# A change to a kernel

A Trainium2 kernel in raw Bass for eight cores. Each change is traced through the code before it is run; then its result is given, and at the end why.

## The inputs

From the reference program:

~~~python
D_MODEL = 1024
BATCH = 8
SEQ = 2048
DEPTH = 1
DEC_BATCH = 128
DEC_SEQ = 8
PAST_LEN = 16384
MIX_W = D_MODEL
LRU_W = MIX_W // 2
LRU_HEADS = 8
LRU_HD = LRU_W // LRU_HEADS
LRU_C = 8.0
CONV_W = 4
POOL_W = MIX_W - LRU_W
POOL_WINDOWS = (2, 4, 8, 16)
POOL_GROUPS = len(POOL_WINDOWS)
POOL_GW = POOL_W // POOL_GROUPS
POOL_BUF = max(POOL_WINDOWS) - 1
D_FF = ((8 * D_MODEL // 3 + 127) // 128) * 128
FFN_CONV_W = 3
EPS = 1e-6
def setup_inputs(seed: int = 0) -> dict:
    key = jax.random.key(seed)
    ks = iter(jax.random.split(key, 40))
    f32 = jnp.float32
    def nrm(shape, s):
        return jax.random.normal(next(ks), shape, f32) * s
    L = DEPTH
    a0 = jax.random.uniform(next(ks), (L, LRU_W), f32, 0.9, 0.999)
    s = a0 ** (1.0 / LRU_C)
    lam = jnp.log(s) - jnp.log1p(-s)
    return {
        "x_prompt": nrm((BATCH, SEQ, D_MODEL), 1.0),
        "x_sample": nrm((DEC_BATCH, DEC_SEQ, D_MODEL), 1.0),
        "c_prompt": nrm((BATCH, D_MODEL), 1.0),
        "c_sample": nrm((DEC_BATCH, D_MODEL), 1.0),
        "state_conv": nrm((L, DEC_BATCH, CONV_W - 1, LRU_W), 1.0),
        "state_lru": nrm((L, DEC_BATCH, LRU_W), 0.5),
        "state_pool": nrm((L, DEC_BATCH, POOL_BUF, POOL_W), 1.0),
        "state_ffn_conv": nrm((L, DEC_BATCH, FFN_CONV_W - 1, 2 * D_FF), 1.0),
        "w_ada": nrm((L, D_MODEL, 6 * D_MODEL), D_MODEL ** -0.5),
        "b_ada": nrm((L, 6 * D_MODEL), 0.01),
        "g_pre1": 1.0 + nrm((L, D_MODEL), 0.1),
        "w_in": nrm((L, D_MODEL, 2 * LRU_W + POOL_W), D_MODEL ** -0.5),
        "w_conv": nrm((L, CONV_W, LRU_W), CONV_W ** -0.5),
        "b_conv": nrm((L, LRU_W), 0.01),
        "w_a": nrm((L, LRU_HEADS, LRU_HD, LRU_HD), LRU_HD ** -0.5),
        "b_a": nrm((L, LRU_W), 0.01),
        "w_i": nrm((L, LRU_HEADS, LRU_HD, LRU_HD), LRU_HD ** -0.5),
        "b_i": nrm((L, LRU_W), 0.01),
        "lam": lam,
        "w_pool": nrm((L, POOL_GROUPS, POOL_GW, POOL_GW), POOL_GW ** -0.5),
        "pool_scale": 1.0 + nrm((L, POOL_W), 0.1),
        "w_out": nrm((L, LRU_W + POOL_W, D_MODEL), (LRU_W + POOL_W) ** -0.5),
        "g_post1": 1.0 + nrm((L, D_MODEL), 0.1),
        "g_pre2": 1.0 + nrm((L, D_MODEL), 0.1),
        "w_up": nrm((L, D_MODEL, 2 * D_FF), D_MODEL ** -0.5),
        "w_fconv": nrm((L, FFN_CONV_W, 2 * D_FF), FFN_CONV_W ** -0.5),
        "b_fconv": nrm((L, 2 * D_FF), 0.01),
        "w_down": nrm((L, D_FF, D_MODEL), D_FF ** -0.5),
        "g_post2": 1.0 + nrm((L, D_MODEL), 0.1),
    }
~~~

## The kernel

This version passes the check below. Parts that the changes do not touch are left out, as marked.

~~~python
import numpy as np
from contextlib import ExitStack
import concourse.bass as bass
import concourse.mybir as mybir
from concourse.bass_utils import run_bass_kernel_spmd
F32 = mybir.dt.float32
BF16 = mybir.dt.bfloat16
AF = mybir.ActivationFunctionType
ALU = mybir.AluOpType
NCORES = 8
D = 1024
SEQ = 2048
DFF = 2816
NJ = 22
TM = 512
NPT = SEQ // TM
NT = NPT + 1
NS = 17
# ... lines 19 to 21 left out
HC = 2 + SEQ + 160
# ... lines 23 to 25 left out
C_CT, C_ID, C_OH, NC_ = 0, 136, 264, 392
V_CONV, V_GATE, V_PSC, V_FFN, V_G, V_BADA, V_INVC, NV = 0, 24, 40, 44, 220, 252, 300, 360
SC, SL, SP_, PC, PL, PP, NSM = 0, 192, 256, 1216, 1228, 1232, 1292
# ... lines 29 to 31 left out
class Need:
# ... lines 33 to 35 left out
    def __call__(self, sem, v):
        if v > self.got.get(sem.name, 0):
            self.got[sem.name] = v
            self.eng.wait_ge(sem, v)
class Step:
    def __init__(self, sem):
        self.sem = sem
        self.n = 0
    def inc(self, ins):
        ins.then_inc(self.sem, 1)
        self.n += 1
        return self.n
# ... lines 48 to 54 left out
TURN = {key: n + 1 for n, key in enumerate(key for k in range(-1, NT + 1) for key in turns(k))}
def build_nc():
    nc = bass.Bass("TRN2", target_bir_lowering=False)
    def din(name, shape, dt=F32):
        return nc.dram_tensor(name, list(shape), dt, kind="ExternalInput").ap()
    def dout(name, shape, dt=F32):
        return nc.dram_tensor(name, list(shape), dt, kind="ExternalOutput").ap()
# ... lines 62 to 64 left out
    vecs_d = din("vecs", [128, NV])
# ... lines 66 to 83 left out
    with ExitStack() as st:
        def at(name, off, shape, dt=F32):
            return nc.alloc_sbuf_tensor_at("sb_" + name, list(shape), dt, offset=BASE + off)
        def sem(name):
            return st.enter_context(nc.semaphore(name))
        vecs = at("vecs", 0, [128, NV])
        dvec = at("dvec", 1440, [128, 32])
        stats = at("stats", 1568, [128, 72])
        identb = at("identb", 1856, [128, 128], BF16)
        stM = at("stM", 2112, [128, NSM])
        ohP = at("ohP", 7296, [49, 128], BF16)
        ohS = at("ohS", 7552, [49, 128], BF16)
        h2T = at("h2T", 8192, [128, 8, HC], BF16)
        w_in_sb = at("w_in_sb", 43584, [128, 12, 8, 128], BF16)
        w_out_sb = at("w_out_sb", 68160, [128, 8, 1024], BF16)
        wg_sb = at("wg_sb", 84544, [128, 8, 128], BF16)
        wpool_sb = at("wpool_sb", 86592, [128, 4, 128], BF16)
# ... lines 101 to 112 stand in the diff
        mbuf = at("mbuf", 165440, [128, 4, TM])
        xcb = at("xcb", 173632, [128, 2, TM], BF16)
# ... lines 115 to 121 stand in the diff
        stage = at("stage", 8192, [128, 2, 8, 1024], BF16)
        bada = at("bada", 40960, [12, 512])
        lowr = at("lowr", 40960, [49, 1024], BF16)
# ... lines 125 to 130 stand in the diff
        wu = at("wu", 140864, [128, 4, 8, 2, 128], BF16)
        acc = at("acc", 157248, [128, 3, 2, 512])
        stF = at("stF", 169536, [128, 2, NJ, 17, 2])
        NWA = 18
        wdA = at("wdA", 175520, [128, NWA, 1024], BF16)
# ... lines 136 to 139 left out
        ps = st.enter_context(nc.psum_tensor("ps", [128, 8, 512], F32))
        d_vecs, d_cst, d_bada, d_sel, d_stm, d_stf = [sem("d_" + n) for n in ("vecs", "cst", "bada", "sel", "stm", "stf")]
        d_gb = [sem("d_gb%d" % i) for i in range(2)]
        d_ada = [sem("d_ada%d" % i) for i in range(2)]
        d_win = [sem("d_win%d" % i) for i in range(2)]
        d_wg, d_wpool, d_wout = sem("d_wg"), sem("d_wpool"), sem("d_wout")
        d_xn = [sem("d_xn%d" % i) for i in range(2)]
        d_x0 = [sem("d_x0%d" % i) for i in range(2)]
        d_xr = [sem("d_xr%d" % i) for i in range(2)]
        d_x1 = [sem("d_x1%d" % i) for i in range(2)]
        d_ms = [sem("d_ms%d" % i) for i in range(2)]
        d_mS1, d_mG, d_mS2 = sem("d_mS1"), sem("d_mG"), sem("d_mS2")
        d_wu = [sem("d_wu%d" % i) for i in range(4)]
# ... lines 153 to 164 stand in the diff
            return vecs[:, V_CONV + q * 6 + k: V_CONV + q * 6 + k + 1]
        def v_ffn(h, j, k):
            o = V_FFN + (h * NJ + j) * 4 + k
            return vecs[:, o:o + 1]
        def hb_gate(gate, q):
# ... lines 170 to 172 left out
        def stat(base, i, n=1):
            return stats[:, base + i:base + i + n]
        S_N1, S_W, S_N2, S_F = 0, 17, 34, 51
        vg3 = vecs[:, V_GATE:V_GATE + 16].rearrange("p (q k) -> p q k", k=4)
# ... lines 177 to 187 left out
        def sub(k, i):
            return 4 * k + i
        def src_x(k, i):
            return xs if k == NPT else xp[k * TM + i * 128: k * TM + (i + 1) * 128, :]
        def bank2(lo):
            return ps[:, lo:lo + 2, :].rearrange("p a b -> p (a b)")
        def x_rows(k, i):
            if k == 0 and i >= 2:
                return x0b[:, i - 2, :], d_x0[i - 2], 16
            return xn[:, i % 2, :], d_xn[i % 2], 16 * (2 * k + i // 2 if k else 1)
        def t_half(key, h):
            return 2 * (TURN[key] - 1) + h + 1
        def w_bank(k, i):
# ... lines 201 to 206 stand in the diff
        def last_turn(k):
            return 2 * max(TURN[key] for kk in range(-1, k + 1) for key in turns(kk))
        def u_cols(i):
            return (STEP * i, 512) if i < NPT else (STEP * NPT, 170)
        def u_ps(n, h, shift):
            b = ps[:, 2 * (n % 4) + h, :]
# ... lines 213 to 217 left out
            if n % NT < NPT:
                return a[:, 0:STEP]
            return a[:, 0:NMIX].rearrange("p (s w) -> p s w", w=8)
        def u_pair(n):
            r = 2 * (n % 4)
# ... lines 223 to 228 stand in the diff
            need = Need(pe)
            def ada(pi):
                lo = ada_bank(pi)
                need(a_silu, 1)
                need(d_bada, 16)
                need(d_sel, 16)
                need(d_ada[pi % 2], 16 * (pi // 2 + 1))
                if pi >= 2:
# ... lines 237 to 248 stand in the diff
                for half in range(2):
                    ins = pe.matmul(ps[:, half, :], lhsT=onerow[:, :], rhs=rt[0:17, ROWS[pi] % 2, half * 512:(half + 1) * 512], start=True, stop=True)
                ins.then_inc(p_bc, 1)
            def P(k, g):
                N = seqs(k)[0]
                need(d_win[0], 16)
                need(a_T, max(t_half((1, k, i), 1) for i in range(nsub(k))))
                need(v_rw, sub(k - 2, 3) + 1)
# ... lines 257 to 264 stand in the diff
                if q < 2:
                    need(a_P, 4 * k + 2 * q + 2)
                else:
# ... lines 268 to 280 stand in the diff
                for gate in range(2):
                    ins = pe.matmul(ps[:, 6 + gate, 0:N], lhsT=wg_sb[:, 2 * q + gate, :], rhs=xcb[:, q % 2, 0:N], start=True, stop=True)
                ins.then_inc(p_Gt, 1)
            def Z(k, g):
                N = seqs(k)[0]
                need(d_wpool, 16)
                pe.wait_ge(v_pz, 4 * k + g + 1)
                need(a_th, 4 * k + 4)
                if k >= 1:
                    need(v_rw, sub(k - 1, 1) + 1)
                need(a_Z, 4 * k + g - 1)
                pe.matmul(ps[:, 6 + g % 2, 0:N], lhsT=wpool_sb[:, g, :], rhs=pzin[:, g, 0:N], start=True, stop=True).then_inc(p_Z, 1)
            def W(k, i):
                lo = w_bank(k, i)
# ... lines 295 to 297 left out
                if lo == 0:
                    need(a_T, last_turn(k))
                    need(v_ada, 6)
                elif lo == 6:
# ... lines 302 to 304 left out
                for half in range(2):
                    for kk in range(8):
                        ins = pe.matmul(ps[:, lo + half, :], lhsT=mixT[:, kk, i * 128:(i + 1) * 128], rhs=w_out_sb[:, kk, half * 512:(half + 1) * 512],
                                        start=(kk == 0), stop=(kk == 7))
                ins.then_inc(p_W, 1)
            def T(key):
                kind, k, i = key
                n = TURN[key]
                need(a_id, 1)
# ... lines 314 to 320 stand in the diff
                if k == 0 and kind == 1:
                    need(a_bc, 1)
                elif key == (2, NPT, 0):
                    need(v_c, 2)
                else:
                    it = k - 1 if kind == 1 else k + 1
                    if it == 0:
# ... lines 328 to 340 stand in the diff
                c0, N = u_cols(i)
                need(d_wu[j % 4], 16 * (j // 4 + 1))
                need(g_ms, 1)
                need(a_T, t_half((2, min(i, NPT - 1), 3), 1) if i < NPT else 2 * len(TURN))
                if n == 0:
                    need(a_T, t_half((2, NPT - 1, 3), 1))
                if n == 1:
                    need(v_rw, sub(NPT - 1, 3) + 1)
                    need(a_gg, 4 * NT)
                if n == 3:
                    need(v_rw, NS)
                for h in range(2):
                    need(v_c, 2 * (n - 4) + h + 1)
                    if (n - 4) % NT == NPT:
                        need(v_hs, (n - 4) // NT + 1)
                    for kk in range(8):
                        ins = pe.matmul(ps[:, 2 * (n % 4) + h, 0:N], lhsT=wu[:, j % 4, kk, h, :], rhs=h2T[:, kk, c0:c0 + N], start=(kk == 0), stop=(kk == 7))
                    ins.then_inc(p_U, 1)
            def Dn(i):
# ... lines 360 to 362 left out
                if i < 4:
                    n = NU - 4 + i
                    need(v_c, 2 * n + 2)
                    if n % NT == NPT:
                        need(v_hs, n // NT + 1)
                need(v_FS, i - 3)
                for j in range(NJ):
# ... lines 370 to 372 left out
                    for half in range(2):
                        ins = pe.matmul(ps[:, r + half, :], lhsT=fT[:, j, i * 128:(i + 1) * 128], rhs=wd[:, half * 512:(half + 1) * 512],
                                        start=(j == 0), stop=(j == NJ - 1))
                ins.then_inc(p_D, 1)
            ada(0)
            bcast(0)
# ... lines 379 to 388 stand in the diff
                    Q(k, 1)
                    if k == 1:
                        ada(4)
                    gates(k, 0)
                    Q(k, 2)
# ... lines 394 to 397 left out
                    if k == 0:
                        ada(2)
# ... lines 400 to 419 left out
            for n in range(4, NU):
                U(n)
            for i in range(NS):
                Dn(i)
        def act_prog(act):
            need = Need(act)
            ch = Step(a_ch)
            def rstd(base, i, n, c, done):
                act.wait_ge(a_ch, c)
                c = ch.inc(act.activation(out=stat(base, i, n), in_=stat(base, i, n), func=AF.Ln, scale=1.0 / D, bias=EPS))
                act.wait_ge(a_ch, c)
                act.activation(out=stat(base, i, n), in_=stat(base, i, n), func=AF.Exp, scale=-0.5).then_inc(done, 1)
            def norm1(k, i0):
# ... lines 433 to 464 stand in the diff
                if not has(k, i):
                    return
                for h in range(2):
                    act.wait_ge(p_T, t_half(key, h))
                    src = ps[:, h, :].rearrange("p (c t) -> p c t", c=4)
                    if kind == 1:
                        need(p_B, 4 * k)
                        act.copy(out=hT[:, 4 * h:4 * h + 4, i * 128:(i + 1) * 128], in_=src).then_inc(a_T, 1)
                    elif k < NPT:
                        need(p_ada, 6)
                        need(v_ada, 5)
                        c0 = 2 + k * TM + i * 128
                        act.copy(out=h2T[:, 4 * h:4 * h + 4, c0:c0 + 128], in_=src).then_inc(a_T, 1)
                    else:
                        need(g_ms, 1)
                        dst = h2T[:, 4 * h:4 * h + 4, 2 + SEQ:HC].rearrange("p c (s w) -> p c s w", w=10)
                        for c in range(4):
                            ins = act.copy(out=dst[:, c, :, 2:10], in_=src[:, c, :].rearrange("p (s w) -> p s w", w=8))
                        ins.then_inc(a_T, 1)
            def spread(pi, dst):
                act.wait_ge(p_bc, WIDE[pi] + 1)
                act.copy(out=dst[:], in_=bank2(0)).then_inc(a_bc, 1)
            def evP(k, g):
                N, Sq, TS = seqs(k)
                act.wait_ge(p_P, 4 * k + g + 1)
# ... lines 490 to 492 left out
                act.copy(out=pool3(k, g)[:, :, 15:15 + TS], in_=v3(ps[:, 2 + g, 0:N], k)).then_inc(a_P, 1)
            def evQ(k, q):
                N, Sq, TS = seqs(k)
                act.wait_ge(p_X, 4 * k + q + 1)
# ... lines 497 to 502 left out
                act.activation(out=xc[:, q, 0:N], in_=ps[:, b, 0:N], func=AF.Identity, scale=v_conv(q, 3), bias=v_conv(q, 4)).then_inc(a_xc, 1)
                act.wait_ge(p_B, 4 * k + q + 1)
                act.activation(out=gg[:, q, 0:N], in_=ps[:, b + 1, 0:N], func=AF.Gelu_apprx_tanh).then_inc(a_gg, 1)
            def tanh(k, q):
                N = seqs(k)[0]
                act.wait_ge(p_Gt, 4 * k + q + 1)
# ... lines 509 to 511 left out
                act.activation(out=thi[:, q, 0:N], in_=ps[:, 7, 0:N], func=AF.Tanh, scale=0.5, bias=hb_gate(1, q)).then_inc(a_th, 1)
            def decay(k, q):
                if not has(k):
                    return
                N = seqs(k)[0]
                act.wait_ge(a_th, 4 * k + q + 1)
                act.activation(out=thr[:, q, 0:N], in_=thr[:, q, 0:N], func=AF.Exp, scale=hcl(q), bias=hcl(q)).then_inc(a_a, 1)
            def mult(k, p):
                if not has(k):
                    return
                N = seqs(k)[0]
                act.wait_ge(g_a2, 4 * k + 2 * p + 2)
                m = mbuf[:, 2 * p:2 * p + 2, 0:N]
                c = ch.inc(act.activation(out=m, in_=m, func=AF.Ln, scale=-1.0, bias=1.0))
                act.wait_ge(a_ch, c)
                act.activation(out=m, in_=m, func=AF.Exp, scale=0.5, bias=LOGHALF).then_inc(a_em, 1)
            def evZ(k, g):
                N = seqs(k)[0]
                act.wait_ge(p_Z, 4 * k + g + 1)
                need(p_W, sub(k - 1, nsub(max(k - 1, 0)) - 1) + 1)
                act.activation(out=mixT[:, 4 + g, 0:N], in_=ps[:, 6 + g % 2, 0:N], func=AF.Identity, scale=vecs[:, V_PSC + g: V_PSC + g + 1]).then_inc(a_Z, 1)
            def setup():
                act.wait_ge(d_cst, 16)
                act.wait_ge(v_oh, 2)
# ... lines 536 to 541 stand in the diff
                c = ch.inc(act.activation(out=dvec[:, 16:20], in_=vg3[:, :, 2], func=AF.Exp, scale=-1.0))
                act.wait_ge(a_ch, c)
                act.activation(out=dvec[:, 20:24], in_=dvec[:, 16:20], func=AF.Ln, scale=1.0, bias=1.0).then_inc(a_dv, 1)
            def conv0(n):
                j, i = divmod(n, NT)
                for h in range(2):
                    act.wait_ge(p_U, 2 * n + h + 1)
                    need(g_f, n - 2)
                    need(v_hr, 4 * NT)
                    if i == NPT:
                        need(v_hw, j + 1)
                    act.activation(out=u_acc(n, h), in_=u_ps(n, h, 0), func=AF.Identity, scale=v_ffn(h, j, 2), bias=v_ffn(h, j, 3)).then_inc(a_acc, 1)
            def gelu(n):
                act.wait_ge(v_c, 2 * n + 1)
                act.activation(out=u_acc(n, 0), in_=u_acc(n, 0), func=AF.Gelu_apprx_tanh).then_inc(a_gelu, 1)
            def resF(i):
                act.wait_ge(p_D, i + 1)
# ... lines 559 to 565 left out
            act.dma_start(out=xr[0:17, 0, :], in_=gvec_d[0:1, :].to_broadcast([17, D])).then_inc(d_gb[0], 16)
            act.dma_start(out=xr[0:17, 1, :], in_=gvec_d[1:2, :].to_broadcast([17, D])).then_inc(d_gb[1], 16)
# ... lines 568 to 631 left out
            for i in range(NS):
                resF(i)
        def dve_prog(v):
            need = Need(v)
            ch = Step(v_ch)
            def setup():
                v.memset(silu[:], 0.0)
                v.memset(onerow[:], 0.0)
                c = ch.inc(v.memset(ohP[:], 0.0))
                v.wait_ge(v_ch, c)
                v.memset(onerow[0:1, :], 1.0).then_inc(v_oh, 1)
# ... lines 643 to 648 stand in the diff
                v.tensor_scalar(out=dv4[:, 0, :], in0=vg3[:, :, 0], scalar1=0.5, scalar2=None, op0=ALU.mult)
                v.tensor_scalar(out=dv4[:, 1, :], in0=vg3[:, :, 1], scalar1=0.5, scalar2=None, op0=ALU.mult).then_inc(v_dv, 1)
                v.wait_ge(a_dv, 1)
                v.tensor_scalar(out=dv4[:, 3, :], in0=dvec[:, 20:24], scalar1=-4.0, scalar2=None, op0=ALU.mult).then_inc(v_dv, 1)
            def ev_ada(pi):
                v.wait_ge(p_ada, pi + 1)
                lo = ada_bank(pi)
                src = ps[0:17, lo:lo + 2, :].rearrange("p a b -> p (a b)")
                if pi in ROWS:
                    r = ROWS[pi]
                    need(d_ms[r % 2], 16 * (r // 2))
                    if r >= 2:
                        need(p_bc, r - 1)
                    out = rt[0:17, r % 2, :]
                    need(d_gb[r % 2], 16 * (1 + r // 2))
                    if pi in (0, 3):
                        v.scalar_tensor_tensor(out=out, in0=src, scalar=1.0, in1=xr[0:17, r % 2, :], op0=ALU.add, op1=ALU.mult).then_inc(v_ada, 1)
# ... lines 666 to 689 stand in the diff
                W = 15 + TS
# ... lines 691 to 697 stand in the diff
                lo = 16 - w
                for l in range(1, g + 2):
                    sh = 2 ** (l - 1)
                    lo = lo + sh
                    n3 = v3(pAB[:, l % 2, 0:Sq * W], k)
                    c = ch.inc(v.tensor_tensor(out=n3[:, :, lo:W], in0=cur[:, :, lo:W], in1=cur[:, :, lo - sh:W - sh], op=ALU.add))
                    v.wait_ge(v_ch, c)
                    cur = n3
                need(p_Z, 4 * (k - 1) + g + 1)
                ins = v.scalar_tensor_tensor(out=v3(pzin[:, g, 0:N], k), in0=cur[:, :, 15:15 + TS], scalar=1.0 / w, in1=e3[:, :, 15:15 + TS],
                                             op0=ALU.mult, op1=ALU.subtract)
                if k > 0:
                    ins.then_inc(v_pz, 1)
                    return
                c = ch.inc(ins)
                v.wait_ge(v_ch, c)
                p15 = pAB[:, g % 2, 0:15]
                c = ch.inc(v.tensor_tensor(out=p15, in0=cur[:, 0, 15:30], in1=vecs[:, V_INVC + g * 15: V_INVC + (g + 1) * 15], op=ALU.mult))
                v.wait_ge(v_ch, c)
                v.tensor_tensor(out=pzin[:, g, 0:15], in0=p15, in1=e3[:, 0, 15:30], op=ALU.subtract).then_inc(v_pz, 1)
            def conv(k, q):
# ... lines 719 to 724 left out
                v.wait_ge(v_ch, c)
                c = ch.inc(v.scalar_tensor_tensor(out=x3, in0=ev[:, :, 1:1 + TS], scalar=v_conv(q, 1), in1=x3, op0=ALU.mult, op1=ALU.add))
                v.wait_ge(v_ch, c)
                v.scalar_tensor_tensor(out=x3, in0=ev[:, :, 2:2 + TS], scalar=v_conv(q, 2), in1=x3, op0=ALU.mult, op1=ALU.add).then_inc(v_xc, 1)
            def btA(k, q):
                if not has(k):
                    return
                N = seqs(k)[0]
# ... lines 733 to 735 left out
            def btB(k, q):
# ... lines 737 to 741 left out
                if k < NPT:
                    v.tensor_tensor(out=thi[:, q, 0:N], in0=thi[:, q, 0:N], in1=mbuf[:, q, 0:N], op=ALU.mult).then_inc(v_bt, 1)
# ... lines 744 to 749 left out
                v.wait_ge(v_ch, c)
                ch.inc(v.tensor_tensor(out=b3[:, :, 0], in0=b3[:, :, 0], in1=tmp, op=ALU.add))
                v.memset(a3[:, :, 0], 0.0).then_inc(v_bt, 1)
            def scan(k, q):
                if not has(k):
                    return
                N = seqs(k)[0]
                v.wait_ge(v_bt, 4 * k + q + 1)
                need(g_hs, 4 * (k - 1) + q + 1)
                init = stM[:, PL + q:PL + q + 1] if k < NPT else 0.0
                v.tensor_tensor_scan(out=xc[:, q, 0:N], data0=thr[:, q, 0:N], data1=thi[:, q, 0:N], initial=init, op0=ALU.mult, op1=ALU.add).then_inc(v_hr, 1)
            def mix(k, q):
                if not has(k):
                    return
                N = seqs(k)[0]
                v.wait_ge(v_hr, 4 * k + q + 1)
                need(a_gg, 4 * k + q + 1)
                need(p_W, sub(k - 1, nsub(max(k - 1, 0)) - 1) + 1)
                v.tensor_tensor(out=mixT[:, q, 0:N], in0=xc[:, q, 0:N], in1=gg[:, q, 0:N], op=ALU.mult).then_inc(v_mix, 1)
            def resid(k, i):
                if not has(k, i):
                    return
# ... lines 772 to 777 stand in the diff
                v.tensor_tensor(out=xr[:, i % 2, :], in0=rt[:, i % 2, :], in1=xr[:, i % 2, :], op=ALU.add).then_inc(v_x1, 1)
            def n2(k, i):
                if not has(k, i):
                    return
                s = sub(k, i)
# ... lines 783 to 791 stand in the diff
                need(d_stf, 16)
                v.tensor_copy(out=u_pair(n)[:, :, 1:17, 0:2], in_=stF[:, :, j, 1:17, :]).then_inc(v_hw, 1)
            def hsave(n):
                j = n // NT
                need(v_hw, j + 1)
                v.tensor_copy(out=stF[:, :, j, :, :], in_=u_pair(n)[:, :, :, 8:10]).then_inc(v_hs, 1)
            def taps(n):
                j = n // NT
                c = [0, 0]
                for h in range(2):
                    v.wait_ge(a_acc, 2 * n + h + 1)
                    a = u_acc(n, h)
                    c[h] = ch.inc(v.scalar_tensor_tensor(out=a, in0=u_ps(n, h, 1), scalar=v_ffn(h, j, 1), in1=a, op0=ALU.mult, op1=ALU.add))
                for h in range(2):
                    v.wait_ge(v_ch, c[h])
                    a = u_acc(n, h)
                    v.scalar_tensor_tensor(out=a, in0=u_ps(n, h, 2), scalar=v_ffn(h, j, 0), in1=a, op0=ALU.mult, op1=ALU.add).then_inc(v_c, 1)
# ... lines 809 to 814 left out
            def resF(i):
                v.wait_ge(a_rF, i + 1)
                need(d_G2, 32)
                v.scalar_tensor_tensor(out=rt2[:, i % 2, :], in0=bank2(d_bank(i)), scalar=stat(S_F, i), in1=G2[:, i // 16, :], op0=ALU.mult, op1=ALU.mult).then_inc(v_FS, 1)
                v.wait_ge(v_FS, i + 1)
                v.wait_ge(d_xl[i % 4], 16 * (i // 4 + 1))
                v.tensor_tensor(out=x1l[:, i % 4, :], in0=rt2[:, i % 2, :], in1=x1l[:, i % 4, :], op=ALU.add).then_inc(v_F, 1)
            setup()
            ev_ada(0)
            n1(0, 0)
            n1(0, 1)
# ... lines 826 to 831 stand in the diff
                for g in range(4):
                    pool_adds(k, g)
                for q in range(4):
                    conv(k, q)
                    if k == 1 and q == 1:
# ... lines 837 to 874 left out
        def pool_prog(g):
            need = Need(g)
            def ada(pi):
                need(p_ada, pi - 1)
                g.dma_start(out=stage[:, pi % 2], in_=w_ada[PARTS[pi]].rearrange("k p n -> p k n")).then_inc(d_ada[pi % 2], 16)
            def halo_p(k, c):
                need(v_init, 1)
                need(v_pz, 4 * k + c - 1)
                if k < NPT:
                    need(g_tp, 4 * (k - 1) + c + 1)
                    src = stM[:, PP + c * 15: PP + (c + 1) * 15].rearrange("p (s r) -> p s r", s=1)
                else:
                    need(d_stm, 16)
                    need(g_tp, 4 * k + c - 1)
                    src = stM[:, SP_ + c * 240: SP_ + (c + 1) * 240].rearrange("p (s r) -> p s r", r=15)
                g.tensor_copy(out=pool3(k, c)[:, :, 0:15], in_=src).then_inc(g_hp, 1)
            def tail_p(k, c):
                TS = seqs(k)[2]
                g.wait_ge(a_P, 4 * k + c + 1)
                g.wait_ge(g_hp, 4 * k + c + 1)
                if k < NPT:
                    dst = stM[:, PP + c * 15: PP + (c + 1) * 15].rearrange("p (s r) -> p s r", s=1)
                else:
                    dst = stM[:, SP_ + c * 240: SP_ + (c + 1) * 240].rearrange("p (s r) -> p s r", r=15)
                g.tensor_copy(out=dst, in_=pool3(k, c)[:, :, TS:TS + 15]).then_inc(g_tp, 1)
            def halo_c(k, q):
                need(v_init, 1)
                need(v_xc, 4 * k + q - 1)
                if k < NPT:
                    need(g_tc, 4 * (k - 1) + q + 1)
                    src = stM[:, PC + q * 3: PC + q * 3 + 3].rearrange("p (s r) -> p s r", s=1)
                else:
                    need(d_stm, 16)
                    src = stM[:, SC + q * 48: SC + (q + 1) * 48].rearrange("p (s r) -> p s r", r=3)
                g.tensor_copy(out=conv3(k, q)[:, :, 0:3], in_=src).then_inc(g_hc, 1)
            def tail_c(k, q):
                TS = seqs(k)[2]
                g.wait_ge(a_xc, 4 * k + q + 1)
                g.wait_ge(g_hc, 4 * k + q + 1)
                if k < NPT:
                    dst = stM[:, PC + q * 3: PC + q * 3 + 3].rearrange("p (s r) -> p s r", s=1)
                else:
                    dst = stM[:, SC + q * 48: SC + (q + 1) * 48].rearrange("p (s r) -> p s r", r=3)
                g.tensor_copy(out=dst, in_=conv3(k, q)[:, :, TS:TS + 3]).then_inc(g_tc, 1)
            def xcast(k, q):
                N = seqs(k)[0]
# ... lines 921 to 923 left out
            def decay2(k, q):
                if not has(k):
                    return
                N = seqs(k)[0]
# ... lines 928 to 930 left out
            def hstate(k, q):
# ... lines 932 to 936 left out
                else:
                    need(v_bt, 4 * k + q + 1)
                    g.tensor_copy(out=stM[:, SL + q * 16: SL + (q + 1) * 16], in_=xc[:, q, 0:128].rearrange("p (s t) -> p s t", t=8)[:, :, 7]).then_inc(g_hs, 1)
# ... lines 940 to 947 left out
            def f(n):
# ... lines 949 to 951 left out
                g.wait_ge(v_c, 2 * n + 2)
                g.tensor_tensor(out=fT[:, j, c0:c0 + N], in0=acc[:, n % 3, 0, 0:N], in1=acc[:, n % 3, 1, 0:N], op=ALU.mult).then_inc(g_f, 1)
# ... lines 954 to 956 left out
            g.dma_start(out=wi[:, 8192:12288], in_=w_in[:, 8192:12288]).then_inc(d_win[0], 16)
            g.dma_start(out=wi[:, 0:8192], in_=w_in[:, 0:8192]).then_inc(d_win[1], 16)
# ... lines 959 to 963 left out
            for k in range(NT):
                if k == 2:
                    g.wait_ge(p_ada, 6)
                    g.wait_ge(v_ada, 5)
# ... lines 968 to 989 left out
                if k == 0:
                    ada(4)
                if k == 1:
                    ada(5)
                for q in range(4):
                    decay2(k, q)
                for q in range(4):
                    hstate(k, q)
            load_u(0)
            load_u(1)
            load_u(2)
            load_u(3)
            g.wait_ge(d_x1[0], 16 * (2 * NPT + 1))
            g.wait_ge(d_x1[1], 16 * 2 * NPT)
            g.wait_ge(v_n2, NS)
            g.dma_start(out=wdA[:].rearrange("p j n -> p (j n)"), in_=w_down[:, 0:NWA * 1024]).then_inc(d_wdA, 16)
            for n in range(NU):
                f(n)
                if n % NT == NPT and n // NT + 4 < NJ:
                    load_u(n // NT + 4)
                if n == NT * 20 - 1:
                    g.wait_ge(p_U, 2 * NT * 20)
                    g.dma_start(out=wdB[:].rearrange("p j n -> p (j n)"), in_=w_down[:, NWA * 1024:NJ * 1024]).then_inc(d_wdB, 16)
        def sp_prog(sp):
            need = Need(sp)
            def load_xn(k, i):
                if not has(k, i):
                    return
                if k >= 1:
                    need(v_n1, i + 1 if k == 1 and i < 2 else sub(k, i) - 1)
                sp.dma_start(out=xn[:, i % 2, :], in_=src_x(k, i)).then_inc(d_xn[i % 2], 16)
            def load_xr(k, i):
# ... lines 1022 to 1028 left out
                sp.dma_start(out=xr[:, i % 2, :], in_=src_x(k, i)).then_inc(d_xr[i % 2], 16)
            def spill(k, i):
                if not has(k, i):
                    return
                sp.wait_ge(v_x1, sub(k, i) + 1)
                sp.dma_start(out=x1scr[sub(k, i)], in_=xr[:, i % 2, :]).then_inc(d_x1[i % 2], 16)
            def sample_rows(dst, r, done):
                sp.dma_start(out=dst, in_=modscr[r, 1:17, :].unsqueeze(1).to_broadcast([16, 8, D])).then_inc(done, 16)
            def save_mod(pi):
                r = ROWS[pi]
                sp.wait_ge(v_ada, pi + 1)
                sp.dma_start(out=modscr[r], in_=rt[0:17, r % 2, :]).then_inc(d_ms[r % 2], 16)
# ... lines 1041 to 1049 stand in the diff
            load_xn(1, 1)
            save_mod(2)
            load_g(3, 1)
            load_xn(1, 2)
            load_xn(1, 3)
# ... lines 1055 to 1057 left out
            sp.wait_ge(p_ada, 6)
            sp.wait_ge(p_bc, 3)
            sp.dma_start(out=stM[:, 0:PC], in_=stm_in).then_inc(d_stm, 16)
            save_mod(5)
            for k in range(1, NT + 1):
                if k == NPT - 1:
                    sp.wait_ge(v_n1, 4 * NPT)
                    sp.wait_ge(d_ms[0], 32)
                    sp.wait_ge(d_ms[1], 32)
                    sample_rows(SC1[:], 0, d_mS1)
                if k == NT:
                    sp.wait_ge(v_rw, 4 * NPT)
                    sample_rows(G1[:], 1, d_mG)
                    sp.wait_ge(v_n2, 4 * NPT)
# ... lines 1072 to 1084 left out
            sp.wait_ge(v_bt, 4 * NT)
            sp.wait_ge(p_Gt, 4 * NT)
            sp.wait_ge(g_tc, 4 * NT)
            sp.dma_start(out=stF[:].rearrange("p h j s r -> p (h j s r)"), in_=stf_in).then_inc(d_stf, 16)
            sp.wait_ge(g_hs, 4 * NT)
            sp.wait_ge(g_tp, 4 * NT)
            sp.dma_start(out=st_out[:, 0:NSM], in_=stM[:]).then_inc(d_so, 16)
            sp.wait_ge(p_U, 2 * NU)
            sp.dma_start(out=G2[:, 0, :], in_=modscr[3, 0:1, :].to_broadcast([128, D])).then_inc(d_G2, 16)
            sample_rows(G2[:, 1, :], 3, d_G2)
            def load_x1(i):
                if i >= 4:
                    sp.wait_ge(d_y[i % 4], 16 * (i // 4))
# ... lines 1098 to 1100 left out
                sp.dma_start(out=x1l[:, i % 4, :], in_=x1scr[i]).then_inc(d_xl[i % 4], 16)
            for i in range(4):
                load_x1(i)
            sp.wait_ge(v_hs, NJ)
            sp.dma_start(out=st_out[:, NSM:NST], in_=stF[:].rearrange("p h j s r -> p (h j s r)")).then_inc(d_so, 16)
            for i in range(NS):
                sp.wait_ge(v_F, i + 1)
                dst = ys if i == NS - 1 else yp[i * 128:(i + 1) * 128, :]
                sp.dma_start(out=dst, in_=x1l[:, i % 4, :]).then_inc(d_y[i % 4], 16)
# ... lines 1110 to 1123 left out
def kernel(x_prompt, x_sample, c_prompt, c_sample, state_conv, state_lru, state_pool, state_ffn_conv,
# ... lines 1125 to 1129 left out
    vecs = np.zeros((128, NV), f32)
# ... lines 1131 to 1168 left out
    cst = np.zeros((128, NC_), f32)
# ... lines 1170 to 1188 left out
        core = cst.copy()
# ... lines 1190 to 1227 left out
~~~

## The check

Each version is built for the chip and then run in the instruction-level simulator with its race detector on. The run must end, and the outputs must be finite and agree with the reference within bounds. A version can fail by a data race, a semaphore race, a deadlock, NaN or inf, wrong values, a read of memory that it has not written, or a refusal by the build. The simulator fills memory that was never written with NaN and refuses most reads of bytes that still belong to an earlier tile.

## Change 1, to the kernel above

~~~diff
--- before.py
+++ after.py
@@ -101,12 +101,15 @@
         SC1 = at("SC1", 87616, [128, 1024])
         SC2 = at("SC2", 91712, [128, 1024])
         G1 = at("G1", 95808, [128, 1024])
-        hb = at("hb", 99904, [128, 4, 1024], BF16)
+        hb = at("hb", 99904, [128, 2, 1024], BF16)
+        junk = at("junk", 104000, [128, 1024], BF16)
+        identf = at("identf", 106048, [128, 128])
         mixT = at("mixT", 108096, [128, 8, TM], BF16)
         pzin = at("pzin", 116288, [128, 4, TM], BF16)
         gg = at("gg", 120384, [128, 4, TM])
         xc = at("xc", 128576, [128, 4, TM])
-        SHR = at("SHR", 136768, [49, 2, 1024], BF16)
+        SHR = at("SHR", 136768, [49, 1024], BF16)
+        bin_sb = [at("bin%d" % i, o, [49, 512], BF16) for i, o in enumerate((106560, 138816, 139840))]
         hT = at("hT", 140864, [128, 8, TM], BF16)
         thr = at("thr", 149056, [128, 4, TM])
         thi = at("thi", 157248, [128, 4, TM])
@@ -115,7 +118,6 @@
         extc = at("extc", 175680, [128, 2, 516])
         extp = at("extp", 179808, [128, 2, 528])
         pAB = at("pAB", 184032, [128, 2, 528])
-        junk = at("junk", 184032, [128, 2, 1056], BF16)
         xr = at("xr", 188256, [128, 2, 1024])
         xn = at("xn", 196448, [128, 2, 1024])
         rt = at("rt", 204640, [128, 2, 1024])
@@ -125,6 +127,7 @@
         silu = at("silu", 2112, [128, 8, 49], BF16)
         sel = at("sel", 2912, [12, 12, 49])
         onerow = at("onerow", 5280, [17, 128])
+        shT = at("shT", 5792, [128, 8, 49], BF16)
         cst = at("cst", 128576, [128, NC_])
         x0b = at("x0b", 165440, [128, 2, 1024])
         fT = at("fT", 43584, [128, NJ, NS * 128], BF16)
@@ -153,12 +156,12 @@
         d_wdA, d_wdB, d_G2, d_so = sem("d_wdA"), sem("d_wdB"), sem("d_G2"), sem("d_so")
         d_xl = [sem("d_xl%d" % i) for i in range(4)]
         d_y = [sem("d_y%d" % i) for i in range(4)]
-        p_ada, p_bc, p_T, p_P, p_X, p_B, p_Gt, p_Z, p_W, p_U, p_D = [
-            sem("p_" + n) for n in ("ada", "bc", "T", "P", "X", "B", "Gt", "Z", "W", "U", "D")]
+        p_ada, p_bin, p_bc, p_T, p_P, p_X, p_B, p_Gt, p_Z, p_W, p_U, p_D = [
+            sem("p_" + n) for n in ("ada", "bin", "bc", "T", "P", "X", "B", "Gt", "Z", "W", "U", "D")]
         a_ch, a_silu, a_bc, a_dv, a_id, a_P, a_xc, a_gg, a_th, a_a, a_em, a_rW, a_r2, a_r1, a_T, a_Z, a_acc, a_gelu, a_rF = [
             sem("a_" + n) for n in ("ch", "silu", "bc", "dv", "id", "P", "xc", "gg", "th", "a", "em", "rW", "r2", "r1", "T", "Z", "acc", "gelu", "rF")]
-        v_ch, v_init, v_oh, v_dv, v_ada, v_n1, v_xc, v_pz, v_bt, v_hr, v_mix, v_rw, v_x1, v_n2, v_hw, v_hs, v_c, v_FS, v_F = [
-            sem("v_" + n) for n in ("ch", "init", "oh", "dv", "ada", "n1", "xc", "pz", "bt", "hr", "mix", "rw", "x1", "n2", "hw", "hs", "c", "FS", "F")]
+        v_ch, v_init, v_oh, v_dv, v_ada, v_bin, v_n1, v_xc, v_pz, v_bt, v_hr, v_mix, v_rw, v_x1, v_n2, v_hw, v_hs, v_c, v_FS, v_F = [
+            sem("v_" + n) for n in ("ch", "init", "oh", "dv", "ada", "bin", "n1", "xc", "pz", "bt", "hr", "mix", "rw", "x1", "n2", "hw", "hs", "c", "FS", "F")]
         g_hc, g_hp, g_tc, g_tp, g_xcb, g_a2, g_hs, g_ms, g_f = [
             sem("g_" + n) for n in ("hc", "hp", "tc", "tp", "xcb", "a2", "hs", "ms", "f")]
         def v_conv(q, k):
@@ -201,6 +204,7 @@
             return 6 if k == NPT else (0, 6, 2, 4)[i]
         PARTS = (1, 0, 2, 4, 3, 5)
         ROWS = {0: 0, 2: 1, 3: 2, 5: 3}
+        W0 = (8, 0, 4)
         WIDE = {0: 0, 2: 1, 3: 2}
         def ada_bank(pi):
             return 4 * pi if pi < 2 else 0
@@ -223,6 +227,8 @@
             return ps[:, r:r + 2, 0:170].rearrange("p h (s w) -> p h s w", w=10)
         def u_of(i):
             return NT * (NJ - 1) + min(NPT, ((i + 1) * 128 - 1) // STEP)
+        def seq_rows(k):
+            return ohS[:] if k == NPT else ohP[:].unsqueeze(1).to_broadcast([49, TM // 128, 128])
         def d_bank(i):
             return 2 * ((NU + i) % 4)
         def pe_prog(pe):
@@ -237,12 +243,26 @@
                     need(v_ada, pi)
                     need(a_bc, (1, 1, 1, 2, 3, 3)[pi])
                     need(a_T, (last_turn(-1), last_turn(0))[pi > 2])
+                if pi == 1:
+                    for c in range(8):
+                        for k in range(8):
+                            ins = pe.matmul(ps[:, lo, c * 17:(c + 1) * 17], lhsT=stage[:, 1, k, c * 128:(c + 1) * 128], rhs=silu[:, k, 0:17],
+                                            start=(k == 0), stop=(k == 7))
+                    ins.then_inc(p_ada, 1)
+                    return
                 for half in range(2):
                     pe.matmul(ps[0:49, lo + half, :], lhsT=sel[:, 2 * PARTS[pi] + half, :], rhs=bada[:, :], start=True, stop=False)
                     for k in range(8):
                         ins = pe.matmul(ps[0:49, lo + half, :], lhsT=silu[:, k, :], rhs=stage[:, pi % 2, k, half * 512:(half + 1) * 512],
                                         start=False, stop=(k == 7))
                 ins.then_inc(p_ada, 1)
+            def shift_in(b):
+                need(v_ada, 2)
+                need(d_win[0 if b == 0 else 1], 16)
+                need(v_bin, b - 1)
+                for k in range(8):
+                    ins = pe.matmul(ps[0:49, 6 + b % 2, :], lhsT=shT[:, k, :], rhs=w_in_sb[:, W0[b]:W0[b] + 4, k, :], start=(k == 0), stop=(k == 7))
+                ins.then_inc(p_bin, 1)
             def bcast(pi):
                 need(v_oh, 1)
                 need(v_ada, pi + 1)
@@ -257,8 +277,9 @@
                 need(a_P, 4 * (k - 1) + 4)
                 need(a_gg, 4 * k)
                 for kk in range(8):
-                    ins = pe.matmul(ps[:, 2 + g, 0:N], lhsT=w_in_sb[:, 8 + g, kk, :], rhs=hT[:, kk, 0:N], start=(kk == 0), stop=(kk == 7))
-                ins.then_inc(p_P, 1)
+                    pe.matmul(ps[:, 2 + g, 0:N], lhsT=w_in_sb[:, 8 + g, kk, :], rhs=hT[:, kk, 0:N], start=(kk == 0), stop=False)
+                need(v_bin, 1)
+                pe.matmul(ps[:, 2 + g, 0:N], lhsT=bin_sb[0][:, g * 128:(g + 1) * 128], rhs=seq_rows(k), start=False, stop=True).then_inc(p_P, 1)
             def Q(k, q):
                 N = seqs(k)[0]
                 need(d_win[1], 16)
@@ -268,13 +289,16 @@
                     need(a_gg, 4 * k + q - 1)
                 for half, sg in ((0, p_X), (1, p_B)):
                     for kk in range(8):
-                        ins = pe.matmul(ps[:, 2 + 2 * (q % 2) + half, 0:N], lhsT=w_in_sb[:, 4 * half + q, kk, :], rhs=hT[:, kk, 0:N],
-                                        start=(kk == 0), stop=(kk == 7))
-                    ins.then_inc(sg, 1)
+                        pe.matmul(ps[:, 2 + 2 * (q % 2) + half, 0:N], lhsT=w_in_sb[:, 4 * half + q, kk, :], rhs=hT[:, kk, 0:N],
+                                  start=(kk == 0), stop=False)
+                    need(v_bin, 2 + half)
+                    pe.matmul(ps[:, 2 + 2 * (q % 2) + half, 0:N], lhsT=bin_sb[1 + half][:, q * 128:(q + 1) * 128], rhs=seq_rows(k),
+                              start=False, stop=True).then_inc(sg, 1)
             def gates(k, q):
                 N = seqs(k)[0]
                 need(d_wg, 16)
                 pe.wait_ge(g_xcb, 4 * k + q + 1)
+                need(v_bin, 3)
                 need(a_th, 4 * k + q)
                 need(a_Z, 4 * k)
                 need(v_rw, sub(k - 2, 1) + 1)
@@ -314,7 +338,6 @@
                 need(v_oh, 2)
                 if kind == 1:
                     pe.wait_ge(v_n1, sub(k, i) + 1)
-                    need(v_ada, 2)
                 else:
                     pe.wait_ge(v_n2, sub(k, i) + 1)
                     need(v_ada, 5)
@@ -328,13 +351,16 @@
                         need(a_bc, 2)
                     else:
                         need(v_rw, sub(it - 1, 0) + 1)
-                oh = ohS if k == NPT else ohP
                 for h in range(2):
                     need(a_T, 2 * (n - 2) + h + 1)
                     for c in range(4 * h, 4 * h + 4):
+                        cols = slice(c * 128, (c + 1) * 128)
                         out = ps[:, h, (c % 4) * 128:(c % 4 + 1) * 128]
-                        pe.matmul(out, lhsT=hb[:, n % 4, c * 128:(c + 1) * 128], rhs=identb[:], start=True, stop=False)
-                        ins = pe.matmul(out, lhsT=SHR[:, kind - 1, c * 128:(c + 1) * 128], rhs=oh[:], start=False, stop=True)
+                        if kind == 1:
+                            ins = pe.matmul(out, lhsT=hb[:, i % 2, cols], rhs=identb[:], start=True, stop=True)
+                        else:
+                            pe.matmul(out, lhsT=rt[:, i % 2, cols], rhs=identf[:], start=True, stop=False)
+                            ins = pe.matmul(out, lhsT=SHR[:, cols], rhs=(ohS if k == NPT else ohP)[:], start=False, stop=True)
                     ins.then_inc(p_T, 1)
             def U(n):
                 j, i = divmod(n, NT)
@@ -379,10 +405,14 @@
             ada(1)
             for key in turns(-1):
                 T(key)
+            shift_in(0)
             for k in range(NT + 1):
                 if k < NT:
                     for g in range(4):
                         P(k, g)
+                    if k == 0:
+                        shift_in(1)
+                        shift_in(2)
                     if k == 1:
                         bcast(3)
                     Q(k, 0)
@@ -433,32 +463,27 @@
                 if not has(k, i0):
                     return
                 n = min(2, nsub(k) - i0)
-                need(v_pz, 4 * k)
-                need(a_ch, ch.n)
                 for i in range(i0, i0 + n):
                     rows, done, cnt = x_rows(k, i)
+                    need(a_ch, ch.n)
                     act.wait_ge(done, cnt)
-                    c = ch.inc(act.activation(out=junk[:, i % 2, 0:1024], in_=rows, func=AF.Square, accum_out=stat(S_N1, sub(k, i))))
+                    c = ch.inc(act.activation(out=junk[:], in_=rows, func=AF.Square, accum_out=stat(S_N1, sub(k, i))))
                 rstd(S_N1, sub(k, i0), n, c, a_r1)
             def sqW(k, i):
                 if not has(k, i):
                     return
                 s = sub(k, i)
                 act.wait_ge(p_W, s + 1)
-                if s >= 2:
-                    need(v_x1, s - 1)
-                    need(a_ch, ch.n)
-                else:
-                    need(d_ms[i % 2], 32)
-                    need(p_bc, 3)
-                c = ch.inc(act.activation(out=rt[:, i % 2, :], in_=bank2(w_bank(k, i)), func=AF.Square, accum_out=stat(S_W, s)))
+                need(a_ch, ch.n)
+                c = ch.inc(act.activation(out=junk[:], in_=bank2(w_bank(k, i)), func=AF.Square, accum_out=stat(S_W, s)))
                 rstd(S_W, s, 1, c, a_rW)
             def norm2(k, i):
                 if not has(k, i):
                     return
                 s = sub(k, i)
                 act.wait_ge(v_x1, s + 1)
-                c = ch.inc(act.activation(out=rt[:, i % 2, :], in_=xr[:, i % 2, :], func=AF.Square, accum_out=stat(S_N2, s)))
+                need(a_ch, ch.n)
+                c = ch.inc(act.activation(out=junk[:], in_=xr[:, i % 2, :], func=AF.Square, accum_out=stat(S_N2, s)))
                 rstd(S_N2, s, 1, c, a_r2)
             def evT(key):
                 kind, k, i = key
@@ -536,6 +561,7 @@
                 cT = cst[:, C_CT:C_CT + 136].rearrange("p (k s) -> p k s", k=8)
                 act.activation(out=silu[:, :, 0:17], in_=cT, func=AF.Silu)
                 act.activation(out=silu[:, :, 32:49], in_=cT, func=AF.Silu).then_inc(a_silu, 1)
+                act.copy(out=identf[:], in_=cst[:, C_ID:C_ID + 128])
                 act.copy(out=identb[:], in_=cst[:, C_ID:C_ID + 128]).then_inc(a_id, 1)
             def setup2():
                 act.wait_ge(d_vecs, 16)
@@ -643,6 +669,7 @@
                 v.memset(ohP[0:1, :], 1.0)
                 v.memset(ohP[32:33, :], 1.0)
                 v.wait_ge(d_cst, 16)
+                v.memset(shT[:], 0.0)
                 v.tensor_copy(out=ohS[:], in_=cst[0:49, C_OH:C_OH + 128]).then_inc(v_oh, 1)
             def setup2():
                 v.wait_ge(d_vecs, 16)
@@ -666,24 +693,36 @@
                     else:
                         v.tensor_tensor(out=out, in0=src, in1=xr[0:17, r % 2, :], op=ALU.mult).then_inc(v_ada, 1)
                     return
-                s = 0 if pi == 1 else 1
-                hi = ps[0:32, lo:lo + 2, :].rearrange("p a b -> p (a b)")
-                lo2 = ps[32:49, lo:lo + 2, :].rearrange("p a b -> p (a b)")
-                c = ch.inc(v.tensor_copy(out=lowr[32:49, :], in_=lo2))
-                v.tensor_copy(out=SHR[0:32, s, :], in_=hi)
+                if pi == 1:
+                    need(d_vecs, 16)
+                    need(v_ch, ch.n)
+                    src = ps[:, lo, 0:136].rearrange("p (c s) -> p c s", c=8)
+                    bias = vecs[:, V_BADA:V_BADA + 8].unsqueeze(2).to_broadcast([128, 8, 17])
+                    v.tensor_tensor(out=shT[:, :, 0:17], in0=src, in1=bias, op=ALU.add)
+                    v.tensor_tensor(out=shT[:, :, 32:49], in0=src, in1=bias, op=ALU.add).then_inc(v_ada, 1)
+                    return
+                need(v_bin, 3)
+                split(ps[:, lo:lo + 2, :].rearrange("p a b -> p (a b)"), SHR, 1024, v_ada)
+            def split(src, dst, n, done):
+                c = ch.inc(v.tensor_copy(out=lowr[32:49, 0:n], in_=src[32:49]))
+                v.tensor_copy(out=dst[0:32, :], in_=src[0:32])
                 v.wait_ge(v_ch, c)
-                v.tensor_tensor(out=SHR[32:49, s, :], in0=lo2, in1=lowr[32:49, :], op=ALU.subtract).then_inc(v_ada, 1)
+                v.tensor_tensor(out=dst[32:49, :], in0=src[32:49], in1=lowr[32:49, 0:n], op=ALU.subtract).then_inc(done, 1)
+            def ev_bin(b):
+                v.wait_ge(p_bin, b + 1)
+                need(v_bin, b)
+                split(ps[:, 6 + b % 2, :], bin_sb[b], 512, v_bin)
             def n1(k, i):
                 if not has(k, i):
                     return
-                n = TURN[1, k, i]
                 v.wait_ge(a_r1, 2 * k + i // 2 + 1)
                 if k == NPT:
                     need(d_mS1, 16)
                 else:
                     need(a_bc, 1)
-                need(p_T, 2 * (n - 4))
-                v.scalar_tensor_tensor(out=hb[:, n % 4, :], in0=x_rows(k, i)[0], scalar=stat(S_N1, sub(k, i)), in1=SC1[:], op0=ALU.mult, op1=ALU.mult).then_inc(v_n1, 1)
+                if sub(k, i) >= 2:
+                    need(p_T, 2 * TURN[(1, k, i - 2) if i >= 2 else (1, k - 1, i + 2)])
+                v.scalar_tensor_tensor(out=hb[:, i % 2, :], in0=x_rows(k, i)[0], scalar=stat(S_N1, sub(k, i)), in1=SC1[:], op0=ALU.mult, op1=ALU.mult).then_inc(v_n1, 1)
             def pool_adds(k, g):
                 N, Sq, TS = seqs(k)
                 w = 2 ** (g + 1)
@@ -691,7 +730,6 @@
                 e3 = pool3(k, g)
                 v.wait_ge(a_P, 4 * k + g + 1)
                 v.wait_ge(g_hp, 4 * k + g + 1)
-                need(a_r1, min(2 * k + 2, 2 * NPT + 1))
                 need(v_ch, ch.n)
                 need(v_pz, 4 * k + g)
                 cur = e3
@@ -772,6 +810,11 @@
                 s = sub(k, i)
                 v.wait_ge(a_rW, s + 1)
                 need(*((d_mG, 16) if k == NPT else (a_bc, 2)))
+                if s >= 2:
+                    need(p_T, 2 * TURN[(2, k, i - 2) if i >= 2 else (2, k - 1, i + 2)])
+                else:
+                    need(d_ms[i % 2], 32)
+                    need(p_bc, 3)
                 v.scalar_tensor_tensor(out=rt[:, i % 2, :], in0=bank2(w_bank(k, i)), scalar=stat(S_W, s), in1=G1[:], op0=ALU.mult, op1=ALU.mult).then_inc(v_rw, 1)
                 v.wait_ge(v_rw, s + 1)
                 v.wait_ge(d_xr[i % 2], 16 * (2 * k + i // 2 + 1))
@@ -783,9 +826,7 @@
                 v.wait_ge(a_r2, s + 1)
                 need(v_x1, s + 1)
                 need(*((d_mS2, 16) if k == NPT else (a_bc, 3)))
-                n = TURN[2, k, i]
-                need(p_T, 2 * (n - 4))
-                v.scalar_tensor_tensor(out=hb[:, n % 4, :], in0=xr[:, i % 2, :], scalar=stat(S_N2, s), in1=SC2[:], op0=ALU.mult, op1=ALU.mult).then_inc(v_n2, 1)
+                v.scalar_tensor_tensor(out=rt[:, i % 2, :], in0=xr[:, i % 2, :], scalar=stat(S_N2, s), in1=SC2[:], op0=ALU.mult, op1=ALU.mult).then_inc(v_n2, 1)
             def hwrite(n):
                 j = n // NT
                 v.wait_ge(p_U, 2 * n + 2)
@@ -826,6 +867,9 @@
             ev_ada(1)
             n1(0, 2)
             n1(0, 3)
+            ev_bin(0)
+            ev_bin(1)
+            ev_bin(2)
             v.memset(stM[:, PC:NSM], 0.0).then_inc(v_init, 1)
             setup2()
             for k in range(NT):
@@ -1041,9 +1085,9 @@
             def load_g(gi, slot):
                 sp.dma_start(out=xr[0:17, slot, :], in_=gvec_d[gi:gi + 1, :].to_broadcast([17, D])).then_inc(d_gb[slot], 16)
             sp.dma_start(out=cst[:], in_=cst_d).then_inc(d_cst, 16)
+            sp.dma_start(out=vecs[:], in_=vecs_d).then_inc(d_vecs, 16)
             load_xn(0, 0)
             sp.dma_start(out=x0b[:, 0, :], in_=src_x(0, 2)).then_inc(d_x0[0], 16)
-            sp.dma_start(out=vecs[:], in_=vecs_d).then_inc(d_vecs, 16)
             save_mod(0)
             load_g(2, 0)
             load_xn(1, 0)
~~~

### Trace

1. Hunks in order.
- Buffers: `hb` halves to 2 slots; `junk` moves to 104000; new `identf` at 106048; `SHR` is one row set; `bin_sb` at 106560, 138816 and 139840; `shT` at 5792 inside the stM area.
- Semaphores `p_bin` and `v_bin` are added. `W0` and `seq_rows` are added.
- PE: `ada(1)` becomes a transposed product into bank 4; `shift_in` uses banks 6 and 7; P and Q get a closing bias matmul; `gates` waits on v_bin; T of kind 1 is a plain transpose of `hb`, and T of kind 2 reads `rt` (fp32) against `identf`.
- ACT: the Square outputs of `norm1`, `sqW` and `norm2` go to `junk`; `identf` is copied in setup.
- DVE: `shT` memset, `ev_ada(1)`, `split`, `ev_bin`, new waits in `n1` and `resid`; `n2` writes `rt` instead of `hb`; the a_r1 wait leaves `pool_adds`.
- SP: the vecs load moves earlier.

2. Space. hb ends at 99904+4096 = 104000; junk ends at 106048; identf (512 B) at 106560; bin0 (1024 B) at 107584, below mixT at 108096. SHR ends at 136768+2048 = 138816; bin1 at 139840; bin2 at 140864, where hT begins. shT is 8*49*2 = 784 B, 5792 to 6576, after onerow's end at 5792. These addresses meet exactly and do not overlap.

3. shT against stM. The DVE memset starts at 2112+1216*4 = 6976, above shT. The load of `stM[:, 0:PC]` covers shT, but SP waits `p_ada` 6. ada(5) must follow ada(4), which is printed after Q(1,1), so all three shift_in calls precede it on PE, and the Trainium skill states that matmuls complete in program order. No conflict there.

4. ada(1). Eight groups of eight matmuls go to bank 4, columns c*17. Each start clears the bits of the bank, but the earlier group is already finished and its data stays. Is bank 4 free for P(0,2)? T lost `need(v_ada, 2)`, but shift_in(0) holds `need(v_ada, 2)` and stands before P on PE. That covers banks 4 and 5. The bias comes from `vecs[:, V_BADA:V_BADA + 8]`; its filling is in left-out lines.

5. shift_in. b=0 writes bank 6, b=1 bank 7, b=2 bank 6 again with `need(v_bin, 1)`, after ev_bin(0). gates(0,0) writes 6 and 7 after `need(v_bin, 3)`. W0 = (8, 0, 4) matches P, X and B tiles, and d_win[0] covers tiles 8 to 11 (columns 8192 to 12287). Rows 17 to 31 are zero through the shT memset, so the one-hot product reads finite numbers. Could this start-up stop? DVE runs ev_ada(1), n1(0,2), n1(0,3), ev_bin 0, 1, 2; PE runs ada(1), four T, shift_in(0), P, shift_in(1), shift_in(2). n1(0,2) needs T(1,0,0), which needs only the first n1 and set-up; P(0,0) needs ev_bin(0), which needs p_bin 1 issued before. The chain moves forward.

6. lowr. ev_bin(b) waits v_bin b, so the previous subtract has finished reading lowr[32:49]; ev_ada(4) waits v_bin 3. bada occupies partitions 0 to 11, and lowr is written only on 32 to 48, so ada(2) reading bada is untouched.

7. Operands. `rt` and `identf` are both fp32; the following bf16 matmul adds into the same fp32 columns, as the sel and bada product already does before bf16 ones. The 3-D moving operand of `seq_rows(k)` has 4*128 = 512 elements against 512 output columns; a rule on equal rank is not stated by the Trainium skill, and the element count agrees.

8. hb with 2 slots. n1(k,i) writes slot i%2 after T of the same kind two rows earlier: n1(1,0) waits T(1,0,2), n1(4,0) waits T(1,3,2). T reads `hb[:, i % 2]`. Slot and wait agree. The DVE and PE order in the loop is left out.

9. rt in the loop. resid(k,i) for s >= 2 waits T(2,k,i-2), or (2,k-1,i+2); for instance resid(1,0) waits T(2,0,2) and resid(4,0) waits T(2,3,2). For s = 0 and 1 it waits d_ms 32 and p_bc 3, which release the modulation rows and replace sqW's removed waits. n2 then writes rt after v_x1, so the add has read it. Reuse inside DVE is closed.

10. Who else writes rt's bytes afterwards? rt lies at 204640 and is 8192 B per partition, to 212832. wdA lies at 175520 with 18*1024*2 = 36864 B, to 212384. So wdA covers all of rt slot 0 (204640 to 208736) and most of slot 1. Its load on the gpsimd queue is preceded by `g.wait_ge(d_x1[0], ...)`, `g.wait_ge(d_x1[1], ...)` and `g.wait_ge(v_n2, NS)`.

11. Before the change v_n2 = 17 meant that rt was finished: n2 read xr and wrote hb, and T read hb. Now n2(4,0) writes `rt[:, 0, :]` and increments v_n2 to 17, and that same value releases PE: `pe.wait_ge(v_n2, sub(k, i) + 1)` with sub(4,0)+1 = 17. T(2,4,0) then runs `pe.matmul(out, lhsT=rt[:, i % 2, cols], ...)` for 8 column blocks. The DMA and this read start from the same increment, with nothing between them.

12. Is there another order? The d_x1 counts (16*9 and 16*8) come from spills of xr, which follow v_x1, earlier than n2. The load_u calls before it are gpsimd DMAs into wu (140864 to 157248); their body is left out, but wu holds none of rt's bytes. No printed gpsimd wait before the load names p_T or a_T. Slot 1 is equally loose: T(2,3,3) reads rt[:,1], while resid(4,0) waits only T(2,3,2). DMA writes and PE reads use separate ports and nothing in the hardware orders them.

13. Remaining places. fT (43584 to 139328) covers junk, identf and SHR, but only for j >= 13, long after U(4) has required every a_T. pool_adds may drop the a_r1 wait since junk left pAB. junk reuse waits `need(a_ch, ch.n)`.

14. Forecast. The set-up path and the loop reuse look ordered. The fault is that the wdA load is released by v_n2 = 17 while T of kind 2 still has to read rt, whose bytes it overwrites. The missing order exists on every schedule, so the race detector should report it; wrong values would come only after that. A refusal of the 3-D operands, or a cycle in left-out lines, is the smaller alternative.

Verdict before the run: it fails with a data race (chance of passing: 7 in 100).

### Result

The version failed with a data race.

~~~text
RaceCondition: Single-core race (core 0)
WRITE(sb_wdA_93) without proper synchronization with prior op READ(sb_rt_79) which is PE instruction #1513, but this WRITE is only synchronized with PE instructions through #1480. The current op is SDMA packets on SWDGE queue 0 (qPoolDynamic) engines 0,1,2,3,4,5,6,7,8,9,10,11,12,13,14,15 (#15 on engine 0).
Prior Instruction I-1857 :  PE Matmult out=[dt.float32@ps_set:[[4096, 128], [1, 128]]] in=[dt.float32@sb_identf_60_set:[[128, 128], [1, 128]], dt.float32@sb_rt_79_set:[[2048, 128], [1, 128]]] start_tensor_calc=True stop_tensor_calc=False tile_size=(128, 128) tile_position=(0, 0) 
Current Instruction I-8781 :  PL DMACopy out=[dt.bfloat16@sb_wdA_93_set:[[18432, 128], [9216, 2], [1, 9216]]] in=[dt.float32@w_down_set:[[22528, 128], [9216, 2], [1, 9216]]] queue=qPoolDynamic mode=Copy oob_is_err=True cce_op=AluOpType.bypass single_packet=False ant_dge_precooked=False  update:S[d_wdA]+=16
~~~

## Trying a fix

Step 11 found it: sb_wdA_93 is the `wdA` load, and PE #1513 is a T matmul of kind 2 reading sb_rt_79, beyond the ordered #1480. The load must also wait for every turn's completed reads, `p_T`, covering both `rt` slots.

~~~diff
--- before.py
+++ after.py
@@ -1047,4 +1047,5 @@
             g.wait_ge(d_x1[1], 16 * 2 * NPT)
             g.wait_ge(v_n2, NS)
+            g.wait_ge(p_T, 2 * len(TURN))
             g.dma_start(out=wdA[:].rearrange("p j n -> p (j n)"), in_=w_down[:, 0:NWA * 1024]).then_inc(d_wdA, 16)
             for n in range(NU):
~~~

Each turn adds two to `p_T`, one per half, so the full total follows every PE read of both `rt` slots. The four `load_u` calls stay ahead of the wait. The last turn needs earlier copies by ACT and the sample `n2`, neither printed as depending on `f`. A cycle through left-out scheduling is unlikely, but another overlap in left-out addresses or a wrong value hidden by the race remains possible. Chance of passing: 83 in 100.

The patched version passed the check.

The run confirms that the added wait ends the report and lets the check pass; the patched version was not run on a chip. It cures the fault. The kept `g.wait_ge(v_n2, NS)` is now redundant, because the last kind-2 `T` waits for that count. The patch gives up the overlap of the `wdA` load with the last turn, whose reads needed protection. It also holds every `f(n)`, which stands behind the wait on the gpsimd queue, until that turn is done. The printed code shows no other place to mend.

## Why change 1 failed

A load over a buffer whose last reader is an engine instruction must be ordered, directly or through other waits, after that reader's completed reads; a count that says only that the buffer was written does not give that order. Before the change `v_n2` was enough, since `n2` itself was the reader of `xr` and `T` read `hb`, outside `wdA`. A chip has the hazard too: per the Trainium skill, DMA and engine ports are separate, and only semaphores order engines. Whether bytes land in time to spoil a read is not run.

The trace in hindsight. The forecast was right, by the reported cause. Steps 10 to 12 decided it. One side claim, in step 12, is false, and step 2's "meet exactly" passes over a harmless gap of 512 B between bin0 and `mixT`.

Step 12 calls slot 1 equally loose, but it was already ordered. `resid(4,0)` also waits `a_rW`, which follows `W(4,0)` on PE. `U(0)` needs the `a_T` of T(2,3,3), so that T stands before all four of U(0) to U(3), which are 64 matmuls. The loop bodies give 1512 matmuls ahead of T(2,4,0) if those four are among them; their place before it is in left-out lines, but the reported number agrees with it. So #1513 is the first read of T(2,4,0), in slot 0, and T(2,3,3) lies before #1480, through which the write is already ordered.

The patched version adds one line, and its pass settles the doubts of steps 5 and 7: start-up does not stop, and the 3-D moving operand is accepted by build and simulator. Steps 4, 8 and 12 touch left-out lines (the filling of the bias columns, the loop order, the body of `load_u`) and say so or rest nothing on them.

To carry over. When a change moves an intermediate into another buffer, find every later load that overwrites that buffer's bytes and check that its waits, directly or through others, order it after the new last reader and not only after the writer.
